# A change to a kernel

A Trainium2 kernel in raw Bass. Each change is traced through the code before it is run; then its result is given, and at the end why.

## The inputs

From the reference program:

~~~python
D_MODEL = 2048
BATCH = 1
SEQ = 256
DEPTH = 1
S5_GROUP_CH = 16
S5_STATE = 64
S5_WIDTH = D_MODEL
S5_GROUPS = S5_WIDTH // S5_GROUP_CH
DT_MIN = 1e-3
DT_MAX = 1e-1
DN_QK_HEADS = 16
DN_V_HEADS = 32
DN_HEAD_DIM = 128
DN_KEY_WIDTH = DN_QK_HEADS * DN_HEAD_DIM
DN_VALUE_WIDTH = DN_V_HEADS * DN_HEAD_DIM
DN_CONV_CH = 2 * DN_KEY_WIDTH + DN_VALUE_WIDTH
DN_CONV = 4
DN_CHUNK = 64
N_EXPERTS = 32
TOP_K = 4
D_EXPERT = 512
SWIGLU_LIMIT = 7.0
SWIGLU_ALPHA = 1.702
MOE_BLOCK = 128
DEEPNORM_ALPHA = (2 * DEPTH) ** 0.25
DEEPNORM_BETA = (8 * DEPTH) ** -0.25
LN_EPS = 1e-5
RMS_EPS = 1e-6
L2_EPS = 1e-6
S5_MAX_REAL = -1e-4
OFF_S5 = 0
OFF_QKV = OFF_S5 + S5_WIDTH
OFF_Z = OFF_QKV + DN_CONV_CH
OFF_BETA = OFF_Z + DN_VALUE_WIDTH
OFF_DECAY = OFF_BETA + DN_V_HEADS
OFF_GATE_S5 = OFF_DECAY + DN_V_HEADS
OFF_GATE_DN = OFF_GATE_S5 + D_MODEL
IN_COLS = OFF_GATE_DN + D_MODEL
kernel_name = 'hybrid_s5_gdn_moe_deepnorm'
~~~

The reference program's inputs, by name, type and shape:

~~~text
x: float32 [1, 256, 2048]
w_in: float32 [1, 2048, 18496]
dn_conv_w: float32 [1, 8192, 4]
dn_a_log: float32 [1, 32]
dn_dt_bias: float32 [1, 32]
dn_norm_w: float32 [1, 128]
w_dn_out: float32 [1, 4096, 2048]
s5_lam_re: float32 [1, 128, 64]
s5_lam_im: float32 [1, 128, 64]
s5_log_dt: float32 [1, 128]
s5_b_re: float32 [1, 128, 64, 16]
s5_b_im: float32 [1, 128, 64, 16]
s5_c_re: float32 [1, 128, 16, 64]
s5_c_im: float32 [1, 128, 16, 64]
s5_d: float32 [1, 128, 16]
w_glu_a: float32 [1, 2048, 2048]
w_glu_b: float32 [1, 2048, 2048]
w_mix_out: float32 [1, 2048, 2048]
ln1_g: float32 [1, 2048]
ln1_b: float32 [1, 2048]
w_router: float32 [1, 2048, 32]
b_router: float32 [1, 32]
w_gate: float32 [1, 32, 2048, 512]
b_gate: float32 [1, 32, 512]
w_up: float32 [1, 32, 2048, 512]
b_up: float32 [1, 32, 512]
w_down: float32 [1, 32, 512, 2048]
b_down: float32 [1, 32, 2048]
ln2_g: float32 [1, 2048]
ln2_b: float32 [1, 2048]
~~~

## The kernel

This version passes the check below. Parts that the changes do not touch are left out, as marked.

~~~python
import math
from contextlib import ExitStack
import concourse.bass as bass
from concourse import mybir
ALU = mybir.AluOpType
ACT = mybir.ActivationFunctionType
F32 = mybir.dt.float32
I32 = mybir.dt.int32
AX_X = mybir.AxisListType.X
P = 128
T = 256
MT = T // P
D = 2048
KD = D // P
SC = 256
RING = 3
H_V, H_QK = 32, 16
GROUPS = 8
GV, GQ = H_V // GROUPS, H_QK // GROUPS
LEVELS = 7
OFF_Q = 2048
OFF_K = OFF_Q + H_QK * P
OFF_V = OFF_K + H_QK * P
OFF_Z = OFF_V + H_V * P
OFF_BD = OFF_Z + H_V * P
OFF_GS5 = OFF_BD + 2 * H_V
OFF_GDN = OFF_GS5 + D
STEPS = 64
NCH = T // STEPS
NJ = 64
N_E, TOP_K, F_E = 32, 4, 512
KF = F_E // P
ALPHA = 2.0 ** 0.25
LIMIT, SW_ALPHA = 7.0, 1.702
LN_EPS, RMS_EPS, L2_EPS = 1e-5, 1e-6, 1e-6
TWO_PI = 2.0 * math.pi
TWO_PI_HI = 6.28125
TWO_PI_LO = TWO_PI - TWO_PI_HI
PI_SAFE = 3.1415925
S_GROUP = 0
S_U = S_GROUP + 6 * GROUPS
S_DN = S_U + 8
S_GLU = S_DN + 24
S_MIX = S_GLU + 24
U_USE = 2 * GROUPS
DN_USE = U_USE + 3
GLU_USE = DN_USE + 8
GS5_USE = U_USE + 2
MIX_USE = (GLU_USE + 8, GLU_USE + 8, GS5_USE + 8)
def build(nc, x, w_in, conv_w, a_log, dt_bias, norm_w, w_dn, lam_re, lam_im, log_dt, b_re, b_im, c_re, c_im,
          d_skip, w_glu_a, w_glu_b, w_mix, ln1_g, ln1_b, w_router, b_router, w_gate, b_gate, w_up, b_up,
          w_down, b_down, ln2_g, ln2_b, out):
    ds = bass.ds
    with ExitStack() as ctx:
        def sb(name, shape, dt=F32):
            return ctx.enter_context(nc.sbuf_tensor(name, shape, dt))
        def sem(name):
            return ctx.enter_context(nc.semaphore(name))
        ps = [ctx.enter_context(nc.psum_tensor(f"bank{i}", [P, 512], F32)) for i in range(8)]
        ident = sb("ident", [P, P])
        masks = sb("masks", [P, 8 * P])
        upper = masks[:, 0:P]
        ones = sb("ones", [P, P])
# ... lines 64 to 84 left out
        ARENA = 51000
        arena = sb("arena", [P, ARENA])
        def at(off, *dims):
            n = 1
            for d in dims:
                n *= d
            assert off + n <= ARENA, (off, dims)
            v = arena[:, off:off + n]
            if len(dims) == 1:
                return v
            names = "abcde"[:len(dims)]
            return v.rearrange(f"p ({' '.join(names)}) -> p {' '.join(names)}",
                               **{names[i]: dims[i] for i in range(1, len(dims))})
        ring = at(0, RING, KD, SC)
        XT = 12288
        xT = at(XT, KD, T)
        OT = 16384
        oT = at(OT, H_V, T)
        SH = 24576
# ... lines 104 to 116 left out
        R = at(SH + 7936, GV, P)
# ... lines 118 to 131 left out
        SS = at(SS0, STEPS + 1, 2, NJ)
        BT0 = SS0 + (STEPS + 1) * 2 * NJ
        BT = at(BT0, 2, KD, P)
        CT = at(BT0 + 4096, 2, KD, P)
        MG = BT0 + 8192
        mg = at(MG, KD, T)
        TM = MG + 4096
        Arr = at(TM, 2, NJ)
        Aim = at(TM + 128, 2, NJ)
        m1 = at(TM + 256, 2, NJ)
        m2 = at(TM + 384, 2, NJ)
# ... lines 143 to 154 left out
        h1 = at(SH, MT, D)
        acc = at(SH + 4096, MT, D)
        lnrow = at(XT, 2, D)
        h1T = at(XT, KD, T)
        GW = at(SH + 8192, KD, F_E)
        UW = at(SH + 16384, KD, F_E)
        DW = at(OT, KF, D)
# ... lines 162 to 166 left out
        brow = at(6144, 2, F_E)
        wr = at(7168, KD, N_E)
        ln2row = at(8192, 2, D)
        rt = at(TM, 8, MT, N_E)
        wt = rt[:, 0]
        rm = sb("rm", [P, 8, MT])
        wtT = at(TM + 512, T)[0:N_E]
        const_ready = sem("const_ready")
        load_free, scan_begun = sem("load_free"), sem("scan_begun")
        pro_loaded = sem("pro_loaded")
        slot_loaded = [sem(f"slot{i}_loaded") for i in range(RING)]
        bank_ready = [sem(f"bank{i}_ready") for i in range(3)]
        bank_taken = [sem(f"bank{i}_taken") for i in range(3)]
        xt_ready, xt_taken = sem("xt_ready"), sem("xt_taken")
        bd_ready, glog_ready, gcum_ready, prologue_done = (sem("bd_ready"), sem("glog_ready"), sem("gcum_ready"),
                                                           sem("prologue_done"))
        sp_in, sp_done, kd_in, kd_out = sem("sp_in"), sem("sp_done"), sem("kd_in"), sem("kd_out")
        s5_dve, s5_act, ln_act, rev_ready = sem("s5_dve"), sem("s5_act"), sem("ln_act"), sem("rev_ready")
# ... lines 185 to 198 left out
        s5_loaded, s5_tr, s5_trc, s5_step = sem("s5_loaded"), sem("s5_tr"), sem("s5_trc"), sem("s5_step")
        uch_ready = sem("uch_ready")
        bu_ready, bu_taken, chunk_filled, scan_done = (sem("bu_ready"), sem("bu_taken"), sem("chunk_filled"),
                                                       sem("scan_done"))
        y_ready, y_taken, gd_ready, merged_ready = sem("y_ready"), sem("y_taken"), sem("gd_ready"), sem("merged_ready")
        gelu_done = sem("gelu_done")
        glu_ready, glu_used = sem("glu_ready"), sem("glu_used")
        x_loaded, ln_loaded, ln_step = sem("x_loaded"), sem("ln_loaded"), sem("ln_step")
        h1_ready, ht_ready, ht_taken, logit_ready, wt_ready, wtt_ready, wtt_taken = (
            sem("h1_ready"), sem("ht_ready"), sem("ht_taken"), sem("logit_ready"), sem("wt_ready"),
            sem("wtt_ready"), sem("wtt_taken"))
        rt_loaded, rexp_in, rexp_out = sem("rt_loaded"), sem("rexp_in"), sem("rexp_out")
        bd2_ready, acc0_ready = sem("bd2_ready"), sem("acc0_ready")
        gw_loaded, uw_loaded, dw_loaded, brow_loaded = (sem("gw_loaded"), sem("uw_loaded"), sem("dw_loaded"),
                                                        sem("brow_loaded"))
        gate_done, gate_taken, up_done, up_taken = sem("gate_done"), sem("gate_taken"), sem("up_done"), sem("up_taken")
        sig_ready, hb_ready = sem("sig_ready"), sem("hb_ready")
        htr_ready, htr_taken = sem("htr_ready"), sem("htr_taken")
        dn_ready = [sem(f"down_bank{i}_ready") for i in range(2)]
        dn_taken = [sem(f"down_bank{i}_taken") for i in range(2)]
        ln2_loaded, out_ready, out_done = sem("ln2_loaded"), sem("out_ready"), sem("out_done")
        def in_rows(w):
            return w.rearrange("(p k) n -> p k n", k=KD)
        def tile_rows(w):
            return w.rearrange("(k p) n -> p k n", p=P)
        block = ctx.enter_context(nc.Block())
        @block.sync
        def _(sp):
# ... lines 227 to 231 left out
            sp.dma_start(normw, norm_w.rearrange("(p o) -> p o", o=1)).then_inc(pro_loaded, 16)
            def load_slot(buf, src, bank, taken):
                sp.wait_ge(bank_taken[bank], taken)
                sp.sem_inc(load_free, 1)
                sp.dma_start(ring[:, buf], src).then_inc(slot_loaded[buf], 16)
# ... lines 237 to 248 left out
            for c, cc in enumerate((c_re, c_im)):
                sp.dma_start(craw[:, c], cc.rearrange("(k a) q n -> (a q) k n", k=KD)).then_inc(s5_loaded, 16)
            sp.dma_start(dsk, d_skip.rearrange("(k a) q -> (a q) k", k=KD), allow_slow_non_contiguous=True).then_inc(s5_loaded, 16)
            with sp.Fori(0, 2) as q:
                for r in range(3):
# ... lines 254 to 266 left out
            sp.wait_ge(phase_done[2], 4)
            sp.dma_start(h1, x[0].rearrange("(m p) d -> p m d", p=P)).then_inc(x_loaded, 16)
            sp.dma_start(lnrow[:, 0], ln1_g.partition_broadcast(P)).then_inc(ln_loaded, 16)
            sp.dma_start(lnrow[:, 1], ln1_b.partition_broadcast(P)).then_inc(ln_loaded, 16)
            for r in range(1, 2):
                load_slot((S_MIX + r) % RING, tile_rows(w_mix[:, SC * r:SC * r + SC]), r, MIX_USE[r] + 1)
            with sp.Fori(0, 2) as q:
                for r in range(2, 5):
                    load_slot((S_MIX + r) % RING, tile_rows(w_mix[:, ds(768 * q + SC * r, SC)]), r % 3,
                              MIX_USE[r % 3] + r // 3 + 1 + q)
            def load_gate(e):
                sp.dma_start(GW.rearrange("p k n -> p (k n)"),
                             w_gate[ds(e, 1)].rearrange("o (p k) n -> p (o k n)", k=KD)).then_inc(gw_loaded, 16)
            def load_up(e):
                sp.dma_start(brow[:, 0], b_gate[ds(e, 1)].rearrange("o n -> (o n)").partition_broadcast(P)).then_inc(brow_loaded, 16)
                sp.dma_start(brow[:, 1], b_up[ds(e, 1)].rearrange("o n -> (o n)").partition_broadcast(P)).then_inc(brow_loaded, 16)
                sp.dma_start(UW.rearrange("p k n -> p (k n)"),
                             w_up[ds(e, 1)].rearrange("o (p k) n -> p (o k n)", k=KD)).then_inc(uw_loaded, 16)
            def load_down(e):
                sp.dma_start(DW.rearrange("p k n -> p (k n)"),
                             w_down[ds(e, 1)].rearrange("o (p k) n -> p (o k n)", k=KF)).then_inc(dw_loaded, 16)
            load_gate(0)
            sp.wait_ge(phase_done[3], 4)
            sp.dma_start(wr, w_router.rearrange("(p k) e -> p k e", k=KD)).then_inc(rt_loaded, 16)
            sp.dma_start(rt[:, 7, 0], b_router.partition_broadcast(P)).then_inc(rt_loaded, 16)
            sp.dma_start(rt[:, 7, 1], b_router.partition_broadcast(P)).then_inc(rt_loaded, 16)
            sp.dma_start(bdn[0:N_E, :], b_down).then_inc(rt_loaded, 16)
            load_up(0)
            sp.dma_start(ln2row[:, 0], ln2_g.partition_broadcast(P)).then_inc(ln2_loaded, 16)
            sp.dma_start(ln2row[:, 1], ln2_b.partition_broadcast(P)).then_inc(ln2_loaded, 16)
            with sp.Fori(0, N_E - 1) as e:
                sp.wait_ge(gate_done, e + 1)
                sp.sem_inc(load_free, 1)
                load_gate(e + 1)
                sp.wait_ge(dn_taken[1], 4 * e + 1)
                sp.sem_inc(load_free, 1)
                load_down(e)
                sp.wait_ge(up_taken, 2 * e + 2)
                sp.sem_inc(load_free, 1)
                load_up(e + 1)
            sp.wait_ge(dn_taken[1], 4 * N_E - 3)
            load_down(N_E - 1)
            for m in range(MT):
                sp.wait_ge(out_ready, m + 1)
                sp.dma_start(out[0, m * P:m * P + P, :], h1[:, m]).then_inc(out_done, 16)
            sp.wait_ge(out_done, 32)
        @block.gpsimd
        def _(pool):
# ... lines 315 to 349 left out
            pool.drain()
            g.tensor_scalar(halfmask[:, 0:1], halfmask[:, 1:2], -1.0, 1.0, ALU.mult, ALU.add).then_inc(const_ready, 1)
            with pool.Fori(0, GROUPS) as gi:
                for c in range(2):
# ... lines 354 to 374 left out
                g.tensor_tensor(qd.rearrange("p (b r) d -> p b r d", r=2),
                                qkT[:, 0, :, P:T].unsqueeze(2).to_broadcast([P, GQ, 2, P]),
                                Eg.rearrange("p (b r) d -> p b r d", r=2), ALU.mult)
                pool.drain()
                pool.sem_inc(aux_ready, 1)
            pool.sem_inc(phase_done[0], 1)
            pool.wait_ge(s5_step, 4)
            g.memset(SS[:, 0], 0.0)
            pool.drain()
            with pool.Fori(0, NCH) as ch:
                pool.wait_ge(chunk_filled, ch + 1)
                pool.sem_inc(scan_begun, 1)
                with pool.Fori(0, STEPS) as t:
                    prev = SS[:, ds(t, 1)].rearrange("p o c j -> p (o c) j")
                    cur = SS[:, ds(t + 1, 1)].rearrange("p o c j -> p (o c) j")
                    g.tensor_tensor(m1, Arr, prev, ALU.mult)
                    g.tensor_tensor(m2[:, 0], Aim[:, 0], SS[:, ds(t, 1), 1].rearrange("p o j -> p (o j)"), ALU.mult)
                    g.tensor_tensor(m2[:, 1], Aim[:, 1], SS[:, ds(t, 1), 0].rearrange("p o j -> p (o j)"), ALU.mult)
                    pool.drain()
                    g.tensor_tensor(m1, m1, m2, ALU.add)
                    pool.drain()
                    g.tensor_tensor(cur, cur, m1, ALU.add)
                    pool.drain()
                g.tensor_copy(SS[:, 0], SS[:, STEPS])
                pool.drain()
                pool.sem_inc(scan_done, 1)
            for i in (1, 2, 3):
                pool.sem_inc(phase_done[i], 1)
            pool.wait_ge(phase_done[2], 4)
            g.iota(rt[:, 4], pattern=[[0, MT], [-1, N_E]], base=N_E, channel_multiplier=0,
                   allow_small_or_imprecise_dtypes=True).then_inc(rev_ready, 1)
        @block.tensor
        def _(pe):
            mm, tr = nc.tensor.matmul, nc.tensor.transpose
            pe.wait_ge(pro_loaded, 96)
            pe.wait_ge(const_ready, 1)
            for i in range(8):
# ... lines 412 to 423 left out
            mm(ps[0][:, 0:64], upper, gl2, start=True, stop=True)
            mm(ps[0][:, 64:96], ones[:, :], glog[:, 0], start=True, stop=True).then_inc(gcum_ready, 1)
            pe.wait_ge(prologue_done, 1)
            def project(arrived, buf, bank, use, rhs):
                pe.wait_ge(slot_loaded[buf], arrived)
                pe.wait_ge(bank_taken[bank], use + 1)
                for ct in range(2):
                    for k in range(KD):
                        last = mm(ps[bank][:, ct * T:ct * T + T], ring[:, buf, k, ct * P:ct * P + P], rhs[:, k, :],
                                  start=k == 0, stop=k == KD - 1)
                last.then_inc(bank_ready[bank], 1)
            with pe.Fori(0, GROUPS) as g:
                for r in range(4):
# ... lines 437 to 452 left out
                for c in range(2):
                    pe.wait_ge(gu_ready, 2 * g + c + 1)
                    mm(ps[3 + 2 * c][:, :], ones[:, :], gU[:, c].rearrange("p a t -> p (a t)"),
                       start=True, stop=True).then_inc(gb_ready, 1)
                    for i in range(2):
                        for b in range(GQ):
# ... lines 459 to 510 left out
            def u_slot(s_div, r, use):
                project(16 * (s_div + 1), (S_U + r) % RING, r % 3, use, xT)
# ... lines 513 to 535 left out
            with pe.Fori(0, NCH) as ch:
# ... lines 537 to 547 left out
                for h in range(2):
                    project(16 * ((S_DN // RING + 1) + 2 * ch + h), S_DN % RING, 0, DN_USE + 2 * ch + h, xT)
                    pe.wait_ge(bank_taken[1], DN_USE + 2 * ch + h + 1)
                    for half in range(2):
                        buf = (S_DN + 1 + half) % RING
                        pe.wait_ge(slot_loaded[buf], 16 * ((S_DN + 1 + half) // RING + 1 + 2 * ch + h))
                        for ct in range(2):
                            for k in range(KD):
# ... lines 556 to 558 left out
                    last.then_inc(bank_ready[1], 1)
                pe.wait_ge(scan_done, ch + 1)
                pe.wait_ge(y_taken, ch + 1)
                for k in range(KD):
                    for i in range(4):
# ... lines 564 to 576 left out
            def mix_slot(s16, r, use):
                buf, bank = (S_MIX + r) % RING, 3 + r % 3
                pe.wait_ge(slot_loaded[buf], s16)
                pe.wait_ge(bank_taken[r % 3], use)
                for m in range(MT):
                    for k in range(KD):
                        last = mm(ps[bank][:, m * SC:m * SC + SC], mg[:, k, m * P:m * P + P], ring[:, buf, k, :],
                                  start=k == 0, stop=k == KD - 1)
                last.then_inc(bank_ready[r % 3], 1)
# ... lines 586 to 609 left out
            for m in range(MT):
                for n in range(4):
                    last = mm(ps[(2 + 4 * m + n) % 8][:, :], wtT[:, m * P:m * P + P], bdn[0:N_E, n * 512:n * 512 + 512],
                              start=True, stop=True)
            last.then_inc(bd2_ready, 1)
            pe.wait_ge(acc0_ready, 1)
            def gate(e):
                pe.wait_ge(gw_loaded, 16 * e + 16)
                pe.wait_ge(gate_taken, e + 1)
                for m in range(MT):
                    for k in range(KD):
                        last = mm(ps[m][:, :], h1T[:, k, m * P:m * P + P], GW[:, k, :], start=k == 0, stop=k == KD - 1)
                last.then_inc(gate_done, 1)
            def up(e):
                pe.wait_ge(uw_loaded, 16 * e + 16)
                for m in range(MT):
                    for k in range(KD):
                        last = mm(ps[2 + m][:, :], h1T[:, k, m * P:m * P + P], UW[:, k, :],
                                  start=k == 0, stop=k == KD - 1)
                last.then_inc(up_done, 1)
            def down(e):
                pe.wait_ge(hb_ready, e + 1)
                for m in range(MT):
                    for k in range(KF):
                        last = tr(ps[4 + m][:, k * P:k * P + P], hb[:, m, k::KF], ident[:, :])
                last.then_inc(htr_ready, 1)
                pe.wait_ge(htr_taken, e + 1)
                pe.wait_ge(dw_loaded, 16 * e + 16)
                for n in range(8):
                    pe.wait_ge(dn_taken[n % 2], 4 * e + n // 2 + 1)
                    for k in range(KF):
                        last = mm(ps[6 + n % 2][:, :], hT[:, k, (n // 4) * P:(n // 4) * P + P],
                                  DW[:, k, (n % 4) * 512:(n % 4) * 512 + 512], start=k == 0, stop=k == KF - 1)
                    last.then_inc(dn_ready[n % 2], 1)
            gate(0)
            up(0)
            with pe.Fori(1, N_E) as e:
                gate(e)
                down(e - 1)
                up(e)
            down(N_E - 1)
        @block.scalar
        def _(act):
            A = nc.scalar.activation
            for i in range(0, 8, 2):
                act.wait_ge(xt_ready, i + 1)
                nc.scalar.copy(xT[:, 2 * i:2 * i + 2, :], ps[i][:, :].rearrange("p (k t) -> p k t", k=2)).then_inc(xt_taken, 1)
            act.wait_ge(bd_ready, 1)
            bd = ps[0][:, 0:128].rearrange("p (m c) -> p m c", m=2)
# ... lines 659 to 671 left out
            with act.Fori(0, GROUPS) as g:
# ... lines 673 to 684 left out
                A(rn[:, 0:512], rn[:, 0:512], ACT.Exp, scale=-0.5, bias=lnq)
                A(rn[:, 512:1024], rn[:, 512:1024], ACT.Exp, scale=-0.5).then_inc(rn_ready, 1)
                act.wait_ge(tok_ready, g + 1)
                for c in range(2):
# ... lines 689 to 699 left out
                act.wait_ge(apply_pe, 6 * g + 2)
                nc.scalar.copy(Sst, ps[4][:, :].rearrange("p (a d) -> p a d", a=GV)).then_inc(apply_act, 1)
                act.wait_ge(apply_pe, 6 * g + 3)
                nc.scalar.copy(oT[:, ds(GV * g, GV), 0:P], ps[7][:, :].rearrange("p (a t) -> p a t", a=GV)).then_inc(apply_act, 1)
                act.wait_ge(apply_pe, 6 * g + 6)
                nc.scalar.copy(oT[:, ds(GV * g, GV), P:T], ps[6][:, :].rearrange("p (a t) -> p a t", a=GV)).then_inc(apply_act, 1)
                act.drain()
                A(sq.rearrange("p (a t) -> p a t", a=GV), oT[:, ds(GV * g, GV), :], ACT.Square).then_inc(osq_ready, 1)
# ... lines 708 to 710 left out
                act.drain()
                A(rn, rn, ACT.Exp, scale=-0.5).then_inc(orn_ready, 1)
            act.sem_inc(phase_done[0], 1)
            act.wait_ge(phase_done[0], 4)
            def take_u(bank, use, k):
                act.wait_ge(bank_ready[bank], use + 1)
                nc.scalar.copy(uT[:, k, :], ps[bank][:, :].rearrange("p (k t) -> p k t", k=2)).then_inc(bank_taken[bank], 1)
# ... lines 718 to 732 left out
            for n in range(0, 16):
# ... lines 734 to 736 left out
                if n >= 12:
                    A(dst, src, ACT.Copy, scale=-1.0).then_inc(s5_trc, 1)
                else:
                    nc.scalar.copy(dst, src).then_inc(s5_trc, 1)
            act.sem_inc(bu_taken, 1)
            view = SS[:, 1:STEPS + 1].rearrange("p t c (h k i) -> p h c i k t", h=2, i=4)
            with act.Fori(0, NCH) as ch:
                for c in range(2):
                    for kh in range(2):
                        act.wait_ge(bu_ready, 4 * ch + 2 * c + kh + 1)
                        for i in range(4):
                            nc.scalar.copy(view[:, kh, c, i], ps[4 + i][:, :].rearrange("p (k t) -> p k t", k=8))
# ... lines 749 to 751 left out
                for h in range(2):
                    act.wait_ge(bank_ready[0], DN_USE + 1 + 2 * ch + h)
                    act.wait_ge(merged_ready, 2 * ch + h + 1)
                    A(gdt, ps[0][:, :], ACT.Sigmoid)
                    act.drain()
                    act.sem_inc(bank_taken[0], 1)
                    act.sem_inc(gd_ready, 1)
            act.sem_inc(phase_done[1], 1)
            act.wait_ge(y_taken, NCH + 1)
            for i in range(4):
                last = A(uT[:, 4 * i:4 * i + 4], uT[:, 4 * i:4 * i + 4], ACT.Gelu_apprx_tanh)
            act.drain()
            act.sem_inc(gelu_done, 1)
            with act.Fori(0, 8) as c:
                act.wait_ge(glu_used, c + 1)
                act.wait_ge(bank_ready[1], GLU_USE + c + 1)
                A(ta, ps[1][:, :], ACT.Sigmoid).then_inc(bank_taken[1], 1)
                act.wait_ge(bank_ready[2], GS5_USE + 1 + c)
                A(tb, ps[2][:, :], ACT.Sigmoid).then_inc(bank_taken[2], 1)
                act.drain()
                act.sem_inc(glu_ready, 1)
# ... lines 773 to 782 left out
            for i in range(0, 8, 2):
                act.wait_ge(ht_ready, i + 1)
                nc.scalar.copy(h1T[:, 2 * i:2 * i + 2, :], ps[i][:, :].rearrange("p (k t) -> p k t", k=2)).then_inc(ht_taken, 1)
            for r in range(TOP_K):
                act.wait_ge(rexp_in, r + 1)
                A(rm[:, 4 + r], rm[:, 4 + r], ACT.Exp).then_inc(rexp_out, 1)
            def hidden(e):
                act.wait_ge(gate_taken, e + 2)
                A(sg, gb, ACT.Sigmoid, scale=SW_ALPHA).then_inc(sig_ready, 1)
            def turn(e):
                act.wait_ge(htr_ready, e + 1)
                for m in range(MT):
                    last = nc.scalar.copy(hT[:, :, m * P:m * P + P], ps[4 + m][:, :].rearrange("p (k t) -> p k t", k=KF))
                last.then_inc(htr_taken, 1)
            hidden(0)
            with act.Fori(1, N_E) as e:
                hidden(e)
                turn(e - 1)
            turn(N_E - 1)
            for m in range(MT):
                act.wait_ge(ln_step, MT + m + 1)
                v = stats[:, 50:51]
                A(v, v, ACT.Ln, bias=eps_ln)
                act.drain()
                A(v, v, ACT.Exp, scale=-0.5)
# ... lines 808 to 810 left out
        def _(dve):
            V = nc.vector
# ... lines 813 to 897 left out
                def by_head(v, width):
                    return v.unsqueeze(2).to_broadcast([P, GV, width])
# ... lines 900 to 993 left out
            for c in range(2):
                for g2 in range(2):
                    V.tensor_scalar(cwide[:, c, :, g2, :], craw[:, c], halfmask[:, g2:g2 + 1], None, ALU.mult)
            dve.drain()
            dve.sem_inc(s5_step, 1)
            dve.wait_ge(s5_trc, 16)
            dve.sem_inc(s5_step, 1)
            dve.sem_inc(y_taken, 1)
            dve.sem_inc(merged_ready, 1)
            with dve.Fori(0, NCH) as ch:
                V.tensor_copy(uch, uT[:, :, ds(STEPS * ch, STEPS)]).then_inc(uch_ready, 1)
                for h in range(2):
                    dve.wait_ge(bank_ready[1], DN_USE + 1 + 2 * ch + h)
                    dve.wait_ge(gd_ready, 2 * ch + h + 1)
                    V.tensor_tensor(mg[:, ds(4 * ch + 2 * h, 2), :], ps[1][:, :].rearrange("p (k t) -> p k t", k=2),
                                    gdt.rearrange("p (k t) -> p k t", k=2), ALU.mult)
                    dve.drain()
                    dve.sem_inc(bank_taken[1], 1)
                    dve.sem_inc(merged_ready, 1)
                dve.wait_ge(y_ready, ch + 1)
                for kh in range(2):
                    uv = uT[:, kh * 8:kh * 8 + 8, ds(STEPS * ch, STEPS)]
# ... lines 1016 to 1037 left out
            def take_mix(r, use, cols):
                dve.wait_ge(bank_ready[r % 3], use)
                hv = h1[:, :, cols]
                V.scalar_tensor_tensor(out=hv, in0=hv, scalar=ALPHA, in1=ps[3 + r % 3][:, :].rearrange("p (m n) -> p m n", m=2),
                                       op0=ALU.mult, op1=ALU.add)
                dve.drain()
                dve.sem_inc(bank_taken[r % 3], 1)
# ... lines 1045 to 1069 left out
                dve.wait_ge(ht_ready, i + 1)
                V.tensor_copy(h1T[:, 2 * i:2 * i + 2, :], ps[i][:, :].rearrange("p (k t) -> p k t", k=2)).then_inc(ht_taken, 1)
            lg, eq, oh, rev = rt[:, 1], rt[:, 2], rt[:, 3], rt[:, 4]
            dve.wait_ge(rt_loaded, 64)
            dve.wait_ge(logit_ready, 1)
            V.tensor_tensor(lg, ps[0][:, 0:MT * N_E].rearrange("p (m e) -> p m e", m=MT), rt[:, 7], ALU.add)
            V.memset(wt, 0.0)
            dve.wait_ge(rev_ready, 1)
            dve.drain()
            def wide(v):
                return v.unsqueeze(2).to_broadcast([P, MT, N_E])
            for r in range(TOP_K):
                V.tensor_reduce(rm[:, r], lg, AX_X, ALU.max)
                dve.drain()
# ... lines 1084 to 1088 left out
                dve.drain()
                V.tensor_reduce(rt[:, 5, :, 0:1].rearrange("p m o -> p (m o)"), eq, AX_X, ALU.max)
                dve.drain()
                V.tensor_tensor(oh, eq, rt[:, 5, :, 0:1].to_broadcast([P, MT, N_E]), ALU.is_equal)
                dve.drain()
                V.scalar_tensor_tensor(out=lg, in0=oh, scalar=-3.0e38, in1=lg, op0=ALU.mult, op1=ALU.add)
                dve.wait_ge(rexp_out, r + 1)
                V.tensor_tensor(oh, oh, wide(rm[:, 4 + r]), ALU.mult)
                dve.drain()
                V.tensor_tensor(wt, wt, oh, ALU.add)
                dve.drain()
            V.tensor_reduce(rm[:, 0], wt, AX_X, ALU.add)
            dve.drain()
            V.reciprocal(rm[:, 1], rm[:, 0])
# ... lines 1103 to 1106 left out
            dve.wait_ge(wtt_ready, 1)
            V.tensor_copy(wtT[:, :], ps[1][0:N_E, 0:T]).then_inc(wtt_taken, 1)
            dve.wait_ge(bd2_ready, 1)
            for m in range(MT):
                for n in range(4):
                    V.tensor_copy(acc[:, m, n * 512:n * 512 + 512], ps[(2 + 4 * m + n) % 8][:, :])
            dve.drain()
            dve.sem_inc(acc0_ready, 1)
            dve.sem_inc(gate_taken, 1)
            for b in range(2):
                dve.sem_inc(dn_taken[b], 1)
            def take_gate(e):
                dve.wait_ge(gate_done, e + 1)
                dve.wait_ge(brow_loaded, 32 * e + 32)
                for m in range(MT):
                    V.tensor_tensor(gb[:, m], ps[m][:, :], brow[:, 0], ALU.add)
                dve.drain()
                V.tensor_scalar(gb, gb, LIMIT, None, ALU.min)
                dve.drain()
                dve.sem_inc(gate_taken, 1)
            def take_up(e):
                dve.wait_ge(up_done, e + 1)
                for m in range(MT):
                    V.tensor_tensor(hb[:, m], ps[2 + m][:, :], brow[:, 1], ALU.add)
                dve.drain()
                dve.sem_inc(up_taken, 2)
                V.tensor_scalar(hb, hb, LIMIT, -LIMIT, ALU.min, ALU.max)
                dve.drain()
                V.scalar_tensor_tensor(out=hb, in0=hb, scalar=1.0, in1=gb, op0=ALU.add, op1=ALU.mult)
                dve.drain()
                dve.wait_ge(sig_ready, e + 1)
                for m in range(MT):
                    wcol = wt[:, m, ds(e, 1)] if not isinstance(e, int) else wt[:, m, e:e + 1]
                    V.scalar_tensor_tensor(out=hb[:, m], in0=hb[:, m], scalar=wcol, in1=sg[:, m],
                                           op0=ALU.mult, op1=ALU.mult)
                dve.drain()
                dve.sem_inc(hb_ready, 1)
            def add_down(e):
                for n in range(8):
                    av = acc[:, n // 4, (n % 4) * 512:(n % 4) * 512 + 512]
                    dve.wait_ge(dn_ready[n % 2], 4 * e + n // 2 + 1)
                    V.tensor_tensor(av, av, ps[6 + n % 2][:, :], ALU.add).then_inc(dn_taken[n % 2], 1)
            take_gate(0)
            take_up(0)
            with dve.Fori(1, N_E) as e:
                take_gate(e)
                add_down(e - 1)
                take_up(e)
            add_down(N_E - 1)
            dve.wait_ge(ln2_loaded, 32)
            dve.drain()
            for m in range(MT):
                V.scalar_tensor_tensor(out=h1[:, m], in0=h1[:, m], scalar=ALPHA, in1=acc[:, m], op0=ALU.mult, op1=ALU.add)
                dve.drain()
                norm(m, ln2row, MT + m)
                dve.sem_inc(out_ready, 1)
_INS = ['x', 'w_in', 'dn_conv_w', 'dn_a_log', 'dn_dt_bias', 'dn_norm_w', 'w_dn_out', 's5_lam_re', 's5_lam_im',
# ... lines 1164 to 1166 left out
def kernel(**inputs):
# ... lines 1168 to 1173 left out
    for name in _INS:
        a = _np.ascontiguousarray(inputs[name])
        arrays[f"in_{name}_dram"] = a
        ap = nc.dram_tensor(f"in_{name}_dram", a.shape, _mybir.dt.from_np(a.dtype), kind="ExternalInput").ap()
        args.append(ap if name == 'x' else ap[0])
    o = nc.dram_tensor("out_0_dram", (1, T, D), F32, kind="ExternalOutput").ap()
# ... lines 1180 to 1183 left out
~~~

## The check

Each version is built for the chip and then run in the instruction-level simulator with its race detector on. The run must end, and the outputs must be finite and agree with the reference within bounds. A version can fail by a data race, a semaphore race, a deadlock, NaN or inf, wrong values, a read of memory that it has not written, or a refusal by the build. The simulator fills memory that was never written with NaN and refuses most reads of bytes that still belong to an earlier tile.

## Change 1, to the kernel above

~~~diff
--- before.py
+++ after.py
@@ -31,6 +31,7 @@
 N_E, TOP_K, F_E = 32, 4, 512
 KF = F_E // P
 ALPHA = 2.0 ** 0.25
+CAP = 64
 LIMIT, SW_ALPHA = 7.0, 1.702
 LN_EPS, RMS_EPS, L2_EPS = 1e-5, 1e-6, 1e-6
 TWO_PI = 2.0 * math.pi
@@ -171,7 +172,19 @@
         wt = rt[:, 0]
         rm = sb("rm", [P, 8, MT])
         wtT = at(TM + 512, T)[0:N_E]
+        xg = at(2048, KD, CAP)
+        sgb = at(3072, F_E)
+        ssg = at(3584, F_E)
+        shb = at(4096, F_E)
+        shT = at(4608, KF, CAP)
+        pwT = at(4864, T)
+        ysb = at(0, D)
+        Psel = at(TM + 768, MT, CAP)
+        Pw = at(TM + 768 + MT * CAP, MT, CAP)
+        slots1 = at(TM + 768 + 2 * MT * CAP, CAP)
+        flag = sb("flag", [P, 1], I32)
         const_ready = sem("const_ready")
+        turn_begun = sem("turn_begun")
         load_free, scan_begun = sem("load_free"), sem("scan_begun")
         pro_loaded = sem("pro_loaded")
         slot_loaded = [sem(f"slot{i}_loaded") for i in range(RING)]
@@ -203,6 +216,11 @@
         y_ready, y_taken, gd_ready, merged_ready = sem("y_ready"), sem("y_taken"), sem("gd_ready"), sem("merged_ready")
         gelu_done = sem("gelu_done")
         glu_ready, glu_used = sem("glu_ready"), sem("glu_used")
+        sel_ready, pos_ready, flag_ready, upper_ready = (sem("sel_ready"), sem("pos_ready"), sem("flag_ready"),
+                                                         sem("upper_ready"))
+        p_built, xg_done, xg_taken, y_copied, sc_done, sc_taken, sdn_done = (
+            sem("p_built"), sem("xg_done"), sem("xg_taken"), sem("y_copied"), sem("sc_done"), sem("sc_taken"),
+            sem("sdn_done"))
         x_loaded, ln_loaded, ln_step = sem("x_loaded"), sem("ln_loaded"), sem("ln_step")
         h1_ready, ht_ready, ht_taken, logit_ready, wt_ready, wtt_ready, wtt_taken = (
             sem("h1_ready"), sem("ht_ready"), sem("ht_taken"), sem("logit_ready"), sem("wt_ready"),
@@ -294,18 +312,34 @@
             load_up(0)
             sp.dma_start(ln2row[:, 0], ln2_g.partition_broadcast(P)).then_inc(ln2_loaded, 16)
             sp.dma_start(ln2row[:, 1], ln2_b.partition_broadcast(P)).then_inc(ln2_loaded, 16)
-            with sp.Fori(0, N_E - 1) as e:
-                sp.wait_ge(gate_done, e + 1)
-                sp.sem_inc(load_free, 1)
-                load_gate(e + 1)
-                sp.wait_ge(dn_taken[1], 4 * e + 1)
-                sp.sem_inc(load_free, 1)
-                load_down(e)
-                sp.wait_ge(up_taken, 2 * e + 2)
-                sp.sem_inc(load_free, 1)
-                load_up(e + 1)
-            sp.wait_ge(dn_taken[1], 4 * N_E - 3)
-            load_down(N_E - 1)
+            sp.wait_ge(flag_ready, 1)
+            over = sp.value_load(flag[0:1, 0:1], min_val=0, max_val=1)
+            with sp.If(over < 1):
+                with sp.Fori(0, N_E - 1) as e:
+                    sp.wait_ge(gate_done, e + 1)
+                    sp.sem_inc(load_free, 1)
+                    load_gate(e + 1)
+                    sp.wait_ge(y_copied, 4 * e + 2)
+                    sp.sem_inc(load_free, 1)
+                    load_down(e)
+                    sp.wait_ge(up_taken, 2 * e + 2)
+                    sp.sem_inc(load_free, 1)
+                    load_up(e + 1)
+                sp.wait_ge(y_copied, 4 * N_E - 2)
+                load_down(N_E - 1)
+            with sp.If(over > 0):
+                with sp.Fori(0, N_E - 1) as e:
+                    sp.wait_ge(gate_done, e + 1)
+                    sp.sem_inc(load_free, 1)
+                    load_gate(e + 1)
+                    sp.wait_ge(dn_taken[1], 4 * e + 1)
+                    sp.sem_inc(load_free, 1)
+                    load_down(e)
+                    sp.wait_ge(up_taken, 2 * e + 2)
+                    sp.sem_inc(load_free, 1)
+                    load_up(e + 1)
+                sp.wait_ge(dn_taken[1], 4 * N_E - 3)
+                load_down(N_E - 1)
             for m in range(MT):
                 sp.wait_ge(out_ready, m + 1)
                 sp.dma_start(out[0, m * P:m * P + P, :], h1[:, m]).then_inc(out_done, 16)
@@ -378,31 +412,18 @@
                 pool.drain()
                 pool.sem_inc(aux_ready, 1)
             pool.sem_inc(phase_done[0], 1)
-            pool.wait_ge(s5_step, 4)
-            g.memset(SS[:, 0], 0.0)
-            pool.drain()
-            with pool.Fori(0, NCH) as ch:
-                pool.wait_ge(chunk_filled, ch + 1)
-                pool.sem_inc(scan_begun, 1)
-                with pool.Fori(0, STEPS) as t:
-                    prev = SS[:, ds(t, 1)].rearrange("p o c j -> p (o c) j")
-                    cur = SS[:, ds(t + 1, 1)].rearrange("p o c j -> p (o c) j")
-                    g.tensor_tensor(m1, Arr, prev, ALU.mult)
-                    g.tensor_tensor(m2[:, 0], Aim[:, 0], SS[:, ds(t, 1), 1].rearrange("p o j -> p (o j)"), ALU.mult)
-                    g.tensor_tensor(m2[:, 1], Aim[:, 1], SS[:, ds(t, 1), 0].rearrange("p o j -> p (o j)"), ALU.mult)
-                    pool.drain()
-                    g.tensor_tensor(m1, m1, m2, ALU.add)
-                    pool.drain()
-                    g.tensor_tensor(cur, cur, m1, ALU.add)
-                    pool.drain()
-                g.tensor_copy(SS[:, 0], SS[:, STEPS])
-                pool.drain()
-                pool.sem_inc(scan_done, 1)
             for i in (1, 2, 3):
                 pool.sem_inc(phase_done[i], 1)
             pool.wait_ge(phase_done[2], 4)
             g.iota(rt[:, 4], pattern=[[0, MT], [-1, N_E]], base=N_E, channel_multiplier=0,
-                   allow_small_or_imprecise_dtypes=True).then_inc(rev_ready, 1)
+                   allow_small_or_imprecise_dtypes=True)
+            g.iota(slots1, pattern=[[1, CAP]], base=1, channel_multiplier=0, allow_small_or_imprecise_dtypes=True)
+            g.memset(upper, 1.0)
+            pool.drain()
+            g.affine_select(out=upper, in_=upper, compare_op=ALU.is_ge, fill=0.0, base=0,
+                            pattern=[[1, P]], channel_multiplier=-1)
+            pool.drain()
+            pool.sem_inc(rev_ready, 1)
         @block.tensor
         def _(pe):
             mm, tr = nc.tensor.matmul, nc.tensor.transpose
@@ -613,6 +634,12 @@
                               start=True, stop=True)
             last.then_inc(bd2_ready, 1)
             pe.wait_ge(acc0_ready, 1)
+            sel = rt[:, 6]
+            mm(ps[2][:, 0:N_E], upper, sel[:, 0], start=True, stop=True)
+            mm(ps[2][:, N_E:2 * N_E], ones[:, :], sel[:, 0], start=True, stop=False)
+            mm(ps[2][:, N_E:2 * N_E], upper, sel[:, 1], start=False, stop=True)
+            mm(ps[2][:, 2 * N_E:3 * N_E], ones[:, :], sel[:, 0], start=True, stop=False)
+            mm(ps[2][:, 2 * N_E:3 * N_E], ones[:, :], sel[:, 1], start=False, stop=True).then_inc(pos_ready, 1)
             def gate(e):
                 pe.wait_ge(gw_loaded, 16 * e + 16)
                 pe.wait_ge(gate_taken, e + 1)
@@ -641,13 +668,76 @@
                         last = mm(ps[6 + n % 2][:, :], hT[:, k, (n // 4) * P:(n // 4) * P + P],
                                   DW[:, k, (n % 4) * 512:(n % 4) * 512 + 512], start=k == 0, stop=k == KF - 1)
                     last.then_inc(dn_ready[n % 2], 1)
-            gate(0)
-            up(0)
-            with pe.Fori(1, N_E) as e:
-                gate(e)
-                down(e - 1)
-                up(e)
-            down(N_E - 1)
+            def gather(e):
+                pe.wait_ge(p_built, e + 1)
+                if not isinstance(e, int):
+                    pe.wait_ge(sc_taken, 8 * e - 6)
+                for i in range(2):
+                    for k in range(8):
+                        for m in range(MT):
+                            last = mm(ps[i][:, k * CAP:k * CAP + CAP], h1[:, m, 8 * i + k::KD], Psel[:, m],
+                                      start=m == 0, stop=m == MT - 1)
+                    last.then_inc(xg_done, 1)
+            def expand(bank, w, loaded, e, done):
+                pe.wait_ge(loaded, 16 * e + 16)
+                for k in range(KD):
+                    last = mm(ps[bank][0:CAP, :], xg[:, k, :], w[:, k, :], start=k == 0, stop=k == KD - 1)
+                last.then_inc(done, 1)
+            def sgate(e):
+                pe.wait_ge(xg_taken, 2 * e + 2)
+                pe.wait_ge(gate_taken, e + 1)
+                expand(2, GW, gw_loaded, e, gate_done)
+            def sturn(e):
+                pe.wait_ge(hb_ready, e + 1)
+                pe.sem_inc(turn_begun, 1)
+                for m in range(MT):
+                    tr(ps[4][0:CAP, 256 + m * P:256 + m * P + P], Pw[:, m], ident[:, :])
+                for k in range(KF):
+                    last = tr(ps[4][:, k * CAP:k * CAP + CAP], shb[0:CAP, k::KF], ident[0:CAP, 0:CAP])
+                last.then_inc(htr_ready, 1)
+            def sdown(e):
+                pe.wait_ge(htr_taken, e + 1)
+                pe.wait_ge(dw_loaded, 16 * e + 16)
+                pe.wait_ge(sc_taken, 8 * e + 4)
+                for n in range(4):
+                    pe.wait_ge(y_copied, 4 * e + n + 1)
+                    for k in range(KF):
+                        last = mm(ps[5 + n % 2][0:CAP, :], shT[:, k, :], DW[:, k, n * 512:n * 512 + 512],
+                                  start=k == 0, stop=k == KF - 1)
+                    last.then_inc(sdn_done, 1)
+            def scatter(e):
+                pe.wait_ge(y_copied, 4 * e + 6)
+                for n in range(8):
+                    pe.wait_ge(sc_taken, 8 * e + n + 1)
+                    last = mm(ps[(0, 1, 6, 7)[n % 4]][:, :], pwT[0:CAP, (n // 4) * P:(n // 4) * P + P],
+                              ysb[0:CAP, (n % 4) * 512:(n % 4) * 512 + 512], start=True, stop=True)
+                    last.then_inc(sc_done, 1)
+            def sparse(e):
+                gather(e)
+                sturn(e - 1)
+                sgate(e)
+                sdown(e - 1)
+                expand(3, UW, uw_loaded, e, up_done)
+                scatter(e - 1)
+            pe.wait_ge(flag_ready, 1)
+            over = pe.value_load(flag[0:1, 0:1], min_val=0, max_val=1)
+            with pe.If(over < 1):
+                gather(0)
+                sgate(0)
+                expand(3, UW, uw_loaded, 0, up_done)
+                with pe.Fori(1, N_E) as e:
+                    sparse(e)
+                sturn(N_E - 1)
+                sdown(N_E - 1)
+                scatter(N_E - 1)
+            with pe.If(over > 0):
+                gate(0)
+                up(0)
+                with pe.Fori(1, N_E) as e:
+                    gate(e)
+                    down(e - 1)
+                    up(e)
+                down(N_E - 1)
         @block.scalar
         def _(act):
             A = nc.scalar.activation
@@ -794,11 +884,40 @@
                 for m in range(MT):
                     last = nc.scalar.copy(hT[:, :, m * P:m * P + P], ps[4 + m][:, :].rearrange("p (k t) -> p k t", k=KF))
                 last.then_inc(htr_taken, 1)
-            hidden(0)
-            with act.Fori(1, N_E) as e:
-                hidden(e)
-                turn(e - 1)
-            turn(N_E - 1)
+            def sgather(e):
+                for i in range(2):
+                    act.wait_ge(xg_done, 2 * e + i + 1)
+                    nc.scalar.copy(xg[:, 8 * i:8 * i + 8, :], ps[i][:, :].rearrange("p (k t) -> p k t", k=8)).then_inc(xg_taken, 1)
+            def shidden(e):
+                act.wait_ge(gate_taken, e + 2)
+                A(ssg[0:CAP], sgb[0:CAP], ACT.Sigmoid, scale=SW_ALPHA).then_inc(sig_ready, 1)
+            def sturn(e):
+                act.wait_ge(htr_ready, e + 1)
+                nc.scalar.copy(shT, ps[4][:, 0:KF * CAP].rearrange("p (k t) -> p k t", k=KF))
+                nc.scalar.copy(pwT[0:CAP], ps[4][0:CAP, 256:512]).then_inc(htr_taken, 1)
+            def sdown(e):
+                for n in range(4):
+                    act.wait_ge(sdn_done, 4 * e + n + 1)
+                    nc.scalar.copy(ysb[0:CAP, n * 512:n * 512 + 512], ps[5 + n % 2][0:CAP, :]).then_inc(y_copied, 1)
+            act.wait_ge(flag_ready, 1)
+            over = act.value_load(flag[0:1, 0:1], min_val=0, max_val=1)
+            with act.If(over < 1):
+                act.sem_inc(y_copied, 2)
+                sgather(0)
+                shidden(0)
+                with act.Fori(1, N_E) as e:
+                    sgather(e)
+                    sturn(e - 1)
+                    shidden(e)
+                    sdown(e - 1)
+                sturn(N_E - 1)
+                sdown(N_E - 1)
+            with act.If(over > 0):
+                hidden(0)
+                with act.Fori(1, N_E) as e:
+                    hidden(e)
+                    turn(e - 1)
+                turn(N_E - 1)
             for m in range(MT):
                 act.wait_ge(ln_step, MT + m + 1)
                 v = stats[:, 50:51]
@@ -997,12 +1116,29 @@
             dve.drain()
             dve.sem_inc(s5_step, 1)
             dve.wait_ge(s5_trc, 16)
-            dve.sem_inc(s5_step, 1)
+            V.memset(SS[:, 0], 0.0)
+            dve.drain()
             dve.sem_inc(y_taken, 1)
             dve.sem_inc(merged_ready, 1)
             with dve.Fori(0, NCH) as ch:
                 V.tensor_copy(uch, uT[:, :, ds(STEPS * ch, STEPS)]).then_inc(uch_ready, 1)
+                dve.wait_ge(chunk_filled, ch + 1)
+                dve.sem_inc(scan_begun, 1)
                 for h in range(2):
+                    with dve.Fori(h * STEPS // 2, (h + 1) * STEPS // 2) as t:
+                        prev = SS[:, ds(t, 1)].rearrange("p o c j -> p (o c) j")
+                        cur = SS[:, ds(t + 1, 1)].rearrange("p o c j -> p (o c) j")
+                        V.tensor_tensor(m1, Arr, prev, ALU.mult)
+                        V.tensor_tensor(m2[:, 0], Aim[:, 0], SS[:, ds(t, 1), 1].rearrange("p o j -> p (o j)"), ALU.mult)
+                        V.tensor_tensor(m2[:, 1], Aim[:, 1], SS[:, ds(t, 1), 0].rearrange("p o j -> p (o j)"), ALU.mult)
+                        V.tensor_tensor(cur, cur, m1, ALU.add)
+                        dve.drain()
+                        V.tensor_tensor(cur, cur, m2, ALU.add)
+                        dve.drain()
+                    if h == 1:
+                        V.tensor_copy(SS[:, 0], SS[:, STEPS])
+                        dve.drain()
+                        dve.sem_inc(scan_done, 1)
                     dve.wait_ge(bank_ready[1], DN_USE + 1 + 2 * ch + h)
                     dve.wait_ge(gd_ready, 2 * ch + h + 1)
                     V.tensor_tensor(mg[:, ds(4 * ch + 2 * h, 2), :], ps[1][:, :].rearrange("p (k t) -> p k t", k=2),
@@ -1073,7 +1209,9 @@
             dve.wait_ge(rt_loaded, 64)
             dve.wait_ge(logit_ready, 1)
             V.tensor_tensor(lg, ps[0][:, 0:MT * N_E].rearrange("p (m e) -> p m e", m=MT), rt[:, 7], ALU.add)
+            sel = rt[:, 6]
             V.memset(wt, 0.0)
+            V.memset(sel, 0.0)
             dve.wait_ge(rev_ready, 1)
             dve.drain()
             def wide(v):
@@ -1092,7 +1230,9 @@
                 V.tensor_tensor(oh, eq, rt[:, 5, :, 0:1].to_broadcast([P, MT, N_E]), ALU.is_equal)
                 dve.drain()
                 V.scalar_tensor_tensor(out=lg, in0=oh, scalar=-3.0e38, in1=lg, op0=ALU.mult, op1=ALU.add)
+                V.tensor_tensor(sel, sel, oh, ALU.add)
                 dve.wait_ge(rexp_out, r + 1)
+                dve.drain()
                 V.tensor_tensor(oh, oh, wide(rm[:, 4 + r]), ALU.mult)
                 dve.drain()
                 V.tensor_tensor(wt, wt, oh, ALU.add)
@@ -1112,6 +1252,14 @@
                     V.tensor_copy(acc[:, m, n * 512:n * 512 + 512], ps[(2 + 4 * m + n) % 8][:, :])
             dve.drain()
             dve.sem_inc(acc0_ready, 1)
+            pos = rt[:, 5]
+            dve.wait_ge(pos_ready, 1)
+            V.tensor_copy(pos, ps[2][:, 0:MT * N_E].rearrange("p (m e) -> p m e", m=MT))
+            V.tensor_reduce(rm[:, 0, 0:1], ps[2][:, 2 * N_E:3 * N_E], AX_X, ALU.max)
+            dve.drain()
+            V.tensor_scalar(flag[:, :], rm[:, 0, 0:1], CAP + 0.5, None, ALU.is_gt)
+            dve.drain()
+            dve.sem_inc(flag_ready, 1)
             dve.sem_inc(gate_taken, 1)
             for b in range(2):
                 dve.sem_inc(dn_taken[b], 1)
@@ -1146,13 +1294,66 @@
                     av = acc[:, n // 4, (n % 4) * 512:(n % 4) * 512 + 512]
                     dve.wait_ge(dn_ready[n % 2], 4 * e + n // 2 + 1)
                     V.tensor_tensor(av, av, ps[6 + n % 2][:, :], ALU.add).then_inc(dn_taken[n % 2], 1)
-            take_gate(0)
-            take_up(0)
-            with dve.Fori(1, N_E) as e:
-                take_gate(e)
-                add_down(e - 1)
-                take_up(e)
-            add_down(N_E - 1)
+            def column(v, m, e):
+                return v[:, m, e:e + 1] if isinstance(e, int) else v[:, m, ds(e, 1)]
+            def select(e):
+                for m in range(MT):
+                    V.tensor_scalar(Psel[:, m], slots1, column(pos, m, e), column(sel, m, e), ALU.is_equal, ALU.mult)
+                dve.drain()
+                dve.sem_inc(p_built, 1)
+            def stake_gate(e):
+                dve.wait_ge(gate_done, e + 1)
+                dve.wait_ge(brow_loaded, 32 * e + 32)
+                V.tensor_tensor(sgb[0:CAP], ps[2][0:CAP, :], brow[0:CAP, 0], ALU.add)
+                dve.drain()
+                V.tensor_scalar(sgb[0:CAP], sgb[0:CAP], LIMIT, None, ALU.min)
+                dve.drain()
+                dve.sem_inc(gate_taken, 1)
+            def stake_up(e):
+                dve.wait_ge(up_done, e + 1)
+                V.tensor_tensor(shb[0:CAP], ps[3][0:CAP, :], brow[0:CAP, 1], ALU.add)
+                for m in range(MT):
+                    V.tensor_scalar(Pw[:, m], slots1, column(pos, m, e), column(wt, m, e), ALU.is_equal, ALU.mult)
+                dve.drain()
+                dve.sem_inc(up_taken, 2)
+                V.tensor_scalar(shb[0:CAP], shb[0:CAP], LIMIT, -LIMIT, ALU.min, ALU.max)
+                dve.drain()
+                V.scalar_tensor_tensor(out=shb[0:CAP], in0=shb[0:CAP], scalar=1.0, in1=sgb[0:CAP],
+                                       op0=ALU.add, op1=ALU.mult)
+                dve.drain()
+                dve.wait_ge(sig_ready, e + 1)
+                V.tensor_tensor(shb[0:CAP], shb[0:CAP], ssg[0:CAP], ALU.mult)
+                dve.drain()
+                dve.sem_inc(hb_ready, 1)
+            def add_scatter(e):
+                for n in range(8):
+                    av = acc[:, n // 4, (n % 4) * 512:(n % 4) * 512 + 512]
+                    dve.wait_ge(sc_done, 8 * e + n + 1)
+                    V.tensor_tensor(av, av, ps[(0, 1, 6, 7)[n % 4]][:, :], ALU.add).then_inc(sc_taken, 1)
+            over = dve.value_load(flag[0:1, 0:1], min_val=0, max_val=1)
+            with dve.If(over < 1):
+                dve.sem_inc(sc_taken, 4)
+                select(0)
+                stake_gate(0)
+                select(1)
+                stake_up(0)
+                with dve.Fori(1, N_E - 1) as e:
+                    stake_gate(e)
+                    select(e + 1)
+                    stake_up(e)
+                    add_scatter(e - 1)
+                stake_gate(N_E - 1)
+                stake_up(N_E - 1)
+                add_scatter(N_E - 2)
+                add_scatter(N_E - 1)
+            with dve.If(over > 0):
+                take_gate(0)
+                take_up(0)
+                with dve.Fori(1, N_E) as e:
+                    take_gate(e)
+                    add_down(e - 1)
+                    take_up(e)
+                add_down(N_E - 1)
             dve.wait_ge(ln2_loaded, 32)
             dve.drain()
             for m in range(MT):
~~~

### Trace

1. Diff in order.
 - Constants and tiles: `CAP = 64`; `xg` 2048..3072, `sgb` ..3584, `ssg` ..4096, `shb` ..4608, `shT` ..4864, `pwT` ..5120, `ysb` 0..2048; `Psel`, `Pw`, `slots1` at TM+768..TM+1088; `flag` I32.
 - New semaphores: `p_built`, `xg_done`, `xg_taken`, `y_copied`, `sc_done`, `sc_taken`, `sdn_done`, `flag_ready`, `pos_ready`, `turn_begun`, `sel_ready` and `upper_ready`.
 - SP: two branches on `over`.
 - Pool: scan removed; adds `slots1` and a rebuild of `upper`.
 - PE: position matmuls in bank 2, then the sparse functions on banks 0 to 7.
 - ACT: sparse copies and sigmoid.
 - DVE: scan moved in, `sel`, `pos`, `flag`, sparse functions.

2. Space. `acc` ends at SH+8192 = 32768, GW at 40960, UW at 49152. The new TM tiles end at TM+1088. SS0 is in left-out lines, so the sum against 51000 cannot be formed. The low tiles stay below `brow` at 6144 and do not overlap each other.

3. Removed pool scan. Its waits were `s5_step >= 4` and `chunk_filled`. The fourth `s5_step` increment followed `dve.wait_ge(s5_trc, 16)`; the DVE now does its memset of `SS[:, 0]` after that same wait. `chunk_filled` moves with the scan. Pool now increments `phase_done[1..3]` early, but each needs four parties and pool has no work left in those phases. Its later `iota` and `upper` writes wait for `phase_done[2] >= 4`.

4. Scan deadlock? In chunk 0, `uch_ready` goes to PE, `bu_ready` to ACT, `chunk_filled` to DVE. DVE runs t = 0..31, then waits for bank 1 and `gd_ready`; these need PE projections and an ACT sigmoid, neither of which waits on the scan. Half 1 runs t = 32..63, copies `SS[:, STEPS]` to `SS[:, 0]`, drains and gives `scan_done`; PE's y matmuls then go. The visible chain has no cycle.

5. Scan data. Per t, the order is m1, m2[0], m2[1], `V.tensor_tensor(cur, cur, m1, ALU.add)`, drain, `cur += m2`, drain. The sum is Arr·prev + Aim·swapped + input, as before. Is `m1` read too soon? No drain or semaphore stands between its write and that add, but two DVE instructions do. The Trainium skill's VectorE page warns that same-engine read-after-write is unsafe back to back, and reports one intervening DVE op as one of the things that removes it; the same page notes AWS's compiler wants a semaphore for any such pair. Two ops intervene here. `m2[1]`, the immediate predecessor, is read only after the drain. The values should hold; whether the race detector takes the in-between ops as ordering stays open, and this is the main risk. The next trip's write of `m1` is behind drains.

6. Routing. `sel` is zeroed, then drained. Each round adds `oh` to it; a new drain comes before `oh` is scaled. `sel` and `wt` are complete before `acc0_ready`. PE reads `upper` after `acc0_ready`, and DVE has passed `rev_ready` by then. The mask keeps column >= partition, so positions are inclusive counts 1.., matching `slots1` starting at 1.

7. Bank 2 positions. Three groups in disjoint columns run one after the other. A later `start` clears bits, not data, and each group is finished first. DVE had emptied bank 2 before `acc0_ready`. The count of every expert is on all partitions, so `flag[0:1]` suffices. `flag` is drained before `flag_ready`; every branching engine waits on it or is DVE itself. Counts above 64 choose the old dense path, whose code is unchanged.

8. `gather(e)` uses `h1[:, m, 8*i+k::KD]`, giving d = 16p + k, which matches GW's `(p k)`. Out [128, 64], eight per bank, 512 columns: legal. Banks 0 and 1: `sc_taken >= 8e-6`. Seed is 4, so 8e-10 adds are done, that is through index 8(e-2)+5, the last use of bank 1. For e = 1 the value is 2, met by the seed; e = 31 gives 242, adds through 29·8+5.

9. `Psel`: `select(e+1)` follows `stake_gate(e)`, whose `gate_done` comes after gather(e) on PE, where matmuls complete in order. Total `p_built`: 2 + 30 = 32, what gather(31) needs.

10. `xg`: ACT overwrites it after `xg_done` of gather(e), behind expand(3, e-1) on PE. `sgate(e)` waits for `xg_taken >= 2e+2`. Bank 2 is guarded by `gate_taken >= e+1`. Bank 3 has no wait in `expand`; does DVE still read it? `sturn(e-1)` has waited `hb_ready >= e`, given after `stake_up(e-1)` drained.

11. `sturn`: bank 4 columns 0..255 for `shb`, 256..511 for `Pw`. The previous ACT reads are closed by `htr_taken`. `Pw` and `shb` are rewritten only after `up_done` of e+1, issued after sturn(e). `sgb` and `ssg` are held by `sig_ready` and `gate_taken`.

12. `sdown(e)`, banks 5 and 6: seed 2. n = 0 needs 4e+1, so 4e-1 copies are done, through the previous n = 2 on bank 5. `sc_taken >= 8e+4` means all scatter reads of bank 6 are over. `scatter(e)` waits `y_copied >= 4e+6`, all four copies. Its n-th bank needs adds through index 8e+n-4, exactly the bank's last scatter use. `ysb` and `pwT` are rewritten only behind the PE instructions that read them.

13. SP. `load_down(e)` waits `y_copied >= 4e+2`, so sdown(e-1) is finished; for e = 0 the seed 2 meets it; the last is 126 = 2 + 124. GW is guarded by `gate_done`, UW and `brow` by `up_taken`.

14. Sparse deadlock? PE does gather(e), sturn(e-1), sgate(e), sdown(e-1), up(e), scatter(e-1). DVE's add_scatter(e-1) comes after stake_up(e), which needs up(e) and ACT's `shidden(e)`, both before what waits on them. Tail: sdown(31) needs `sc_taken >= 252`, given by add_scatter(30), which precedes add_scatter(31). It ends.

15. Back-to-back add_scatter(30) and (31) touch the same `acc` slices without a drain. scatter(31) n waits for the add four before it, and the earlier write to the slice is eight before, so semaphores order it. All `[0:CAP]` rows read were written on the same rows.

16. Weighing. No certain fault appears in the sparse protocol. The riskiest access is the undrained read of `m1`, covered by the two ops `m2[:, 0]` and `m2[:, 1]` between. If it does not hold, a data race would come first. Forecast: the version is expected to pass, with that one doubt and the unseen arena base.

Verdict before the run: it passes the check (chance of passing: 64 in 100).

### Result

The version failed with a data race.

~~~text
RaceCondition: Single-core race (core 0)
READ(arena) without proper synchronization with prior op WRITE(arena) which is DVE instruction #860, but this READ is only synchronized with DVE instructions through #859.
Prior Instruction I-3738 : DVE TensorTensor out=[dt.float32@arena_set+49536:[[51000, 128], [1, 128]]] in=[dt.float32@arena_set+49280:[[51000, 128], [1, 128]], dt.float32@arena_set:R[DVE_tmp_3745][[51000, 128], [1, 128]]] op=AluOpType.mult 
Current Instruction I-3755 : DVE TensorTensor out=[dt.float32@arena_set:R[DVE_tmp_3764][[51000, 128], [1, 128]]] in=[dt.float32@arena_set:R[DVE_tmp_3764][[51000, 128], [1, 128]], dt.float32@arena_set+49536:[[51000, 128], [1, 128]]] op=AluOpType.add 
~~~

## Trying a fix

Step 5 found it: in the DVE scan, #860 writes `m1` (TM+256, printed as 49536), and `V.tensor_tensor(cur, cur, m1, ALU.add)` reads it while synchronized only through #859. Intervening `m2` writes are not counted as ordering. A `dve.drain()` before that read is needed.

~~~diff
--- before.py
+++ after.py
@@ -1132,4 +1132,5 @@
                         V.tensor_tensor(m2[:, 0], Aim[:, 0], SS[:, ds(t, 1), 1].rearrange("p o j -> p (o j)"), ALU.mult)
                         V.tensor_tensor(m2[:, 1], Aim[:, 1], SS[:, ds(t, 1), 0].rearrange("p o j -> p (o j)"), ALU.mult)
+                        dve.drain()
                         V.tensor_tensor(cur, cur, m1, ALU.add)
                         dve.drain()
~~~

The new drain completes the `m1` and both `m2` writes before the first add. The existing drain still separates the two adds on `cur`, and the last one closes the trip. No count, wait or tile changes. With TM at 49280 the new tiles end at 50368, below 51000. The remaining risk is a second fault in the sparse branches or against left-out lines, which this early stop hid; their printed counts agree. Chance of passing: 82 in 100.

The patched version passed the check.

The run confirms that the added `dve.drain()` ends the reported race and that no second fault was hidden in the branch taken; it was not run on a chip. It cures the fault. Given up is any overlap of the first `cur` add with the `m2` multiplies still in flight, so the loop again has three drains per step, as the Pool loop had. The forecast's 50368 recomputes from TM at 49280. The printed scan shows no other read that lacks a drain.

## Why change 1 failed

The message shows the deciding rule: for the race detector, the two DVE instructions between the write and the read do not count as synchronization. A dependent read needs a drain or a semaphore wait after the write.

Before the change `pool.drain()` stood between the multiplies and the first add. The DVE loop lost that one.

On a chip (not run), harm is unlikely. The VectorE page measured stale same-engine reads but says one intervening DVE op removes them, and here two intervene. That rests on the cases measured there; the page adds that AWS's compiler still wants a semaphore.

The trace in hindsight. Step 5 found the exact pair and asked "Is `m1` read too soon?", then leaned on "The values should hold" because two ops intervene, leaving the detector's view open. Step 16 is the false step: it called the read "covered by the two ops" and turned that open question into a pass.

It let a measurement about stale values stand in for a check of ordering. The race detector asks for synchronization; the measured gap answers only what the chip returned.

The printed code pointed the other way. The old scan drained after the three multiplies, before `g.tensor_tensor(m1, m1, m2, ALU.add)`. DVE code such as `take_up` drains between a write and its dependent read. Step 5 never set the new loop's drains beside the old loop's three, which would have shown that two remain and which one went. The patched version has three again.

The counts of steps 8, 9, 12 and 13 recompute correctly, and the patched version passed with those waits unchanged.

To carry over. When a loop moves from one engine to another and is reordered, take each dependent read of the new loop and find the drain or semaphore wait that stands between it and the write; a drain of the old loop that has no counterpart shows where to look first. Intervening instructions on the same VectorE queue did not count as synchronization for this race detector, even where the VectorE page measured no stale data.
